# A change to a kernel

A Trainium2 kernel in raw Bass. Each change is traced through the code before it is run; then its result is given, and at the end why.

## The inputs

From the reference program:

~~~python
D_MODEL = 1024
BATCH = 1
SEQ = 512
DEPTH = 1
GRID_W = 64
CTX_LEN = 256
N_ADA = 6
DIFF_HEADS = 8
DIFF_DH = 64
Q_W = 2 * DIFF_HEADS * DIFF_DH
K_W = 2 * DIFF_HEADS * DIFF_DH
V_W = DIFF_HEADS * 2 * DIFF_DH
ATTN_OUT = V_W
Q_BLK = 128
ROPE_BASE = 10000.0
SGU_CHUNK = 128
SGU_GROUPS = 8
SGU_W = 1024
SGU_GROUP_W = SGU_W // SGU_GROUPS
Z_W = 2 * SGU_W
GATE_W = 2 * D_MODEL
IN_W = Q_W + K_W + V_W + Z_W + GATE_W
PEER_HEADS = 8
PEER_N_KEYS = 128
PEER_N_EXPERTS = PEER_N_KEYS * PEER_N_KEYS
PEER_TOPK = 16
PEER_PK_DIM = 128
PEER_Q_DIM = 2 * PEER_PK_DIM
PEER_BLK = 128
RMS_EPS = 1e-6
DEPTH_2 = 2
N_MIXERS = 2
RWKV_HEAD = 64
RWKV_HEADS = D_MODEL // RWKV_HEAD
DECAY_LORA = 64
AAA_LORA = 64
MV_LORA = 32
GATE_LORA = 160
GN_EPS = 64e-5
N_RWKV_BRANCHES = 6
ATT_HEADS = 16
QK_HEAD = 64
V_HEAD = 64
Q_LORA = 256
KV_LORA = 128
IDX_HEADS = 8
IDX_DIM = 64
TOPK_MAX = 256
Q_BLOCK = 128
DSA_IN = Q_LORA + KV_LORA + IDX_DIM + IDX_HEADS
REL_BUCKETS = 32
REL_MAX_DIST = 128
def setup_inputs(seed=0):
    out = dict(first_inputs(seed))
    for name, value in second_inputs(seed + 1).items():
        if name != "x":
            out[name + "_2"] = value
    return out
def setup_inputs(seed=0):
    import zlib
    import numpy as np
    out = dict(_drawn_inputs(seed))
    spreads = {}
    factors = {'g_pre_mix': 4.968,
     'g_post_mix': 6.045,
     'g_post_ffn': 8.0,
     'b_gate': 8.0,
     'lambda_q1': 4.087,
     'lambda_q2': 8.0,
     'lambda_k2': 3.921,
     'subln_g': 7.364,
     'sgu_ln_g': 7.849,
     'sgu_ln_b': 7.892,
     'sgu_b': 7.763,
     'rwkv_w1_2': 5.348,
     'rwkv_w2_2': 5.242,
     'rwkv_a0_2': 5.475,
     'rwkv_k_k_2': 8.0,
     'rwkv_k_a_2': 5.014,
     'rwkv_lnx_g_2': 8.0,
     'rwkv_lnx_b_2': 8.0,
     'dsa_q_norm_g_2': 8.0,
     'dsa_kv_norm_g_2': 8.0,
     'dsa_kidx_g_2': 8.0,
     'dsa_kidx_b_2': 8.0,
     'ffn_conv_b_2': 5.959}
    for name, (base, spread) in spreads.items():
        noise = np.random.default_rng([zlib.crc32(name.encode()), seed]).standard_normal(out[name].shape)
        drawn = base * np.exp(spread * noise) if base else spread * noise
        out[name] = __import__('jax').numpy.asarray(drawn.astype(out[name].dtype))
    for name, factor in factors.items():
        out[name] = (out[name] * factor).astype(out[name].dtype)
    return out
~~~

## The kernel

This version passes the check below. Parts that the changes do not touch are left out, as marked.

~~~python
from contextlib import ExitStack, contextmanager
import numpy as np
import concourse.bass as bass
from concourse import mybir
F32 = mybir.dt.float32
F32R = mybir.dt.float32r
U32 = mybir.dt.uint32
BF16 = mybir.dt.bfloat16
ALU = mybir.AluOpType
ACT = mybir.ActivationFunctionType
AX = mybir.AxisListType
P = 128
# ... lines 13 to 15 left out
KD = D // P
# ... lines 17 to 35 left out
        first = min([SEM_BASE, *(sem.num for sem in also)])
        nc.all_engine_barrier(sems_to_clear=range(first, SEM_BASE + len(names)))
def gather_semaphores(nc, ctx, table, slots):
    first = GATHER_BASE[table]
# ... lines 40 to 43 left out
    def __call__(self, ins, wait=True):
# ... lines 45 to 52 left out
        return ctx.enter_context(nc.sbuf_tensor(name, shape, dt, allow_name_mangling=True))
    def ps(name, shape, dt=F32):
        return ctx.enter_context(nc.psum_tensor(name, shape, dt, allow_name_mangling=True))
# ... lines 56 to 68 left out
def split_pair(nc, ctx, name, tokens=T):
    sb, _ = tensors(nc, ctx)
    return tuple(sb(f"{name}_{part}", [P, KD, tokens], F32R) for part in ("hi", "lo"))
def split_lo(dve, split, i, acc, hi_done, copied):
    cols = slice(i * P, (i + 1) * P)
    dve.wait_ge(hi_done, i + 1)
    dve.tensor_tensor(split[1][:, :, cols], acc[:, i % 2], split[0][:, :, cols].bitcast(F32), ALU.subtract).then_inc(copied, 1)
EARLY = 3
def diff_attention(nc, d, split, kept, kept_loaded, branch):
    VH = 8
    KT = LK // P
    SCALE = DH ** -0.5
# ... lines 81 to 84 left out
    with phase(nc, "small_loaded", "turned", "turn_copied",
               "lam_summed", "lam_exp", "turn_out", "v_loaded", "shared_done", "scores_done", "min_done", "exp_done",
               "probs_done", "probs_turned", "probs_copied", "o_done", "o_copied", "squared", "rooted", "rows_done",
               "o_turned", "o_hi", "o_out", "branch_loaded", "branch_hi", "branch_lo", "pool_steps", "dve_steps") as (
# ... lines 89 to 91 left out
            dve_steps), ExitStack() as ctx:
# ... lines 93 to 127 left out
        with nc.Block() as block:
# ... lines 129 to 199 left out
            def _(act):
                def copy_o(m):
                    h, i = divmod(m, TT)
                    act.wait_ge(o_done, m + 1)
                    act.activation(o[:, i, h * P:(h + 1) * P], out, ACT.Copy, scale=rs[:, 0, m:m + 1]).then_inc(o_copied, 1)
                for n in range(0, len(order), 2):
                    what, i = order[n]
                    act.wait_ge(turned, n + 1)
                    act.activation(tile_of(what, i)[1], turned_out(n), ACT.Copy,
                                   scale=-SCALE if what == "q" else 1.0).then_inc(turn_copied, 1)
                act.wait_ge(lam_summed, 1)
                act.activation(lam[:, 2:4], lam[:, 0:2], ACT.Exp).then_inc(lam_exp, 1)
                for n in range(N + PV):
# ... lines 213 to 218 left out
                    if 1 <= n <= N:
# ... lines 220 to 223 left out
                        for c in range(2):
                            act.activation(e[:, m % 2, c], logits(m)[:, c, :], ACT.Exp, bias=st[:, m, c:c + 1], scale=-1.0,
# ... lines 226 to 229 left out
                for k in range(EARLY):
                    act.activation(bh[:, k], braw[:, k], ACT.Copy, scale=bcols[:, 1:2]).then_inc(branch_hi, 1)
# ... lines 232 to 235 left out
            def _(dve):
                step = Steps(dve, dve_steps)
# ... lines 238 to 251 left out
                step(dve.tensor_tensor(lam[:, 4:5], lam[:, 3:4], lam[:, 2:3], ALU.subtract))
                step(dve.tensor_scalar(lam[:, 5:6], lam[:, 4:5], -0.2, None, ALU.add))
                def combine(m):
                    dve.wait_ge(exp_done, 2 * m + 2)
                    step(dve.reciprocal(rs[:, :, m], st[:, m, 2:4]))
# ... lines 257 to 289 left out
                def branch_rest(k):
                    dve.wait_ge(branch_hi, k + 1)
                    dve.scalar_tensor_tensor(bl[:, k], braw[:, k], bcols[:, 1:2], bh[:, k].bitcast(F32), ALU.mult,
                                             ALU.subtract).then_inc(branch_lo, 1)
# ... lines 294 to 299 left out
                for i in range(TT):
                    at = slice(i * P, (i + 1) * P)
                    dve.wait_ge(o_hi, i + 1)
                    dve.tensor_tensor(split[1][:, :, at], row_turn(i), split[0][:, :, at].bitcast(F32),
                                      ALU.subtract).then_inc(o_out, 1)
def input_products(nc, d, kept, kept_loaded):
# ... lines 306 to 311 left out
    before = [sum(tiles[:b]) for b in range(NB + 1)]
# ... lines 313 to 318 left out
    with phase(nc, "r0_loaded", "r1_loaded", "r2_loaded", "r3_loaded", "r4_loaded", "r5_loaded", "r6_loaded", "r7_loaded",
# ... lines 320 to 326 left out
               "pool_steps", "dve_steps") as (
# ... lines 328 to 335 left out
            pool_steps, dve_steps), ExitStack() as ctx:
# ... lines 337 to 426 left out
        with nc.Block() as block:
# ... lines 428 to 583 left out
            def _(act):
# ... lines 585 to 589 left out
                def scale_rows(n):
                    i = row_order[n]
                    act.wait_ge(row_rooted, n + 1)
                    act.activation(rows[:, i], rows[:, i], ACT.Copy, scale=rstd[:, i:i + 1]).then_inc(row_scaled, 1)
                def split_h(u, k):
                    act.activation(h[0][:, k, side(u)], xT[:, k, side(u)], ACT.Identity, bias=vec[:, k, u:u + 1],
                                   scale=gain[:, k, u:u + 1]).then_inc(h_hi, 1)
# ... lines 597 to 599 left out
                for n, i in enumerate(row_order):
# ... lines 601 to 603 left out
                    act.activation(junk, rows[:, i], ACT.Square, scale=D ** -0.5, accum_out=ss[:, i:i + 1]).then_inc(squared, 1)
# ... lines 605 to 649 left out
            def _(pool):
# ... lines 651 to 656 left out
                for n in range(NB * KD):
                    pool.wait_ge(w_hi, n + 1)
                    pool.tensor_tensor(wl[:, n % RING], raw[:, n % RING], wh[:, n % RING].bitcast(F32),
                                       ALU.subtract).then_inc(w_lo, 1)
# ... lines 661 to 665 left out
            def _(dve):
                step = Steps(dve, dve_steps)
# ... lines 668 to 707 left out
                def lower_h(u, k):
# ... lines 709 to 712 left out
                    dve.tensor_tensor(h[1][:, k, side(u)], at, h[0][:, k, side(u)].bitcast(F32), ALU.subtract).then_inc(h_lo, 1)
# ... lines 714 to 751 left out
                for i in range(TT):
                    v = z[:, i, D:2 * D]
                    dve.wait_ge(averaged, i + 1)
                    step(dve.scalar_tensor_tensor(v, v, mv[:, i, 0:1], gv[:], ALU.subtract, ALU.mult))
# ... lines 756 to 770 left out
                for i in range(TT):
                    at = slice(i * P, (i + 1) * P)
                    dve.wait_ge(hi_done, i + 1)
                    dve.tensor_tensor(s[1][:, :, at], turn(i), s[0][:, :, at].bitcast(F32), ALU.subtract).then_inc(lo_done, 1)
# ... lines 775 to 785 left out
def mix_and_query(nc, d, x, branch, keys_in, keys_loaded):
    CR, QB = 16, 4
    with phase(nc, "a0_loaded", "a1_loaded", "a2_loaded", "a3_loaded", "o0_loaded", "o1_loaded", "c0_loaded", "c1_loaded", "c2_loaded",
               "c3_loaded", "a_hi", "a_lo", "o_hi", "o_lo", "c_hi", "c_lo", "gates_loaded", "x0_loaded", "x1_loaded", "x2_loaded",
               "vec_loaded", "a_done", "o_done", "c_used", "c_done", "combined", "rows_ready", "turned", "hi_done", "lo_done",
               "summed", "rooted", "y_read", "x_done", "x0_stored", "x1_stored", "x2_stored", "x3_stored", "out_ready", "q0_stored", "q1_stored", "q2_stored", "q3_stored",
               "row_kept", "pool_steps", "dve_steps") as (
# ... lines 793 to 795 left out
            summed, rooted, y_read, x_done, x0_stored, x1_stored, x2_stored, x3_stored, out_ready, q0_stored, q1_stored, q2_stored, q3_stored,
            row_kept, pool_steps, dve_steps), ExitStack() as ctx:
# ... lines 798 to 849 left out
        with nc.Block() as block:
            @block.sync
            def _(sp):
# ... lines 853 to 876 left out
                def store_q(n):
                    b, t = divmod(n, TT)
                    sp.wait_ge(out_ready, n + 1)
# ... lines 880 to 936 left out
            def _(pe):
# ... lines 938 to 1004 left out
                for b in range(1, QB):
                    for t in range(TT):
                        n = b * TT + t
                        if b == 1:
                            if t < 2:
                                pe.wait_ge(out_ready, t + 1)
                            else:
                                pe.wait_ge(lo_done, TT + 3)
                        elif b == 2:
                            if t < 2:
                                pe.wait_ge(out_ready, 2 + t + 1)
                            else:
                                pe.wait_ge(lo_done, TT + 4)
                        else:
                            pe.wait_ge(out_ready, TT + t + 1)
                        query(b, t)
            @block.scalar
            def _(act):
                def a_split(k):
                    m = k - EARLY
                    act.wait_ge(a_loaded[m % 4], 16 * (m // 4 + 1))
                    act.activation(ah[:, k], araw[:, m % 4], ACT.Copy, scale=sub).then_inc(a_hi, 1)
# ... lines 1027 to 1043 left out
                def square_y(i):
# ... lines 1045 to 1047 left out
                    act.activation(halves(junk[:]), pair(O[i]), ACT.Square, scale=D ** -0.5,
                                   accum_out=st[:, i, 0:1]).then_inc(summed, 1)
                def square_x(i):
                    act.wait_ge(x_done, i + 1)
                    act.wait_ge(summed, 2 * i + 1)
                    act.activation(junk[:], xs[i][:], ACT.Square, scale=D ** -0.5, accum_out=st[:, i, 2:3]).then_inc(summed, 1)
                def copy_q(n):
# ... lines 1055 to 1061 left out
                    act.activation(stage[:, n % 4], query_bank(b, t), ACT.Copy).then_inc(out_ready, 1)
# ... lines 1063 to 1108 left out
            def _(pool):
                steps = Steps(pool, pool_steps)
                roots = 0
                def o_rest(k):
                    pool.wait_ge(o_hi, k + 1)
                    pool.tensor_tensor(ol[:, k], raw[:, k % 2], oh[:, k].bitcast(F32), ALU.subtract).then_inc(o_lo, 1)
                def c_rest(n):
                    pool.wait_ge(c_hi, n + 1)
                    pool.tensor_tensor(cl[:, n % CR], craw[:, n % 4], ch[:, n % CR].bitcast(F32), ALU.subtract).then_inc(c_lo, 1)
# ... lines 1118 to 1144 left out
            def _(dve):
                step = Steps(dve, dve_steps)
# ... lines 1147 to 1156 left out
                def copy_lo(n, i, j):
                    dve.wait_ge(hi_done, j + 1)
                    dve.tensor_tensor(xl[:, :, tok(i)], turn(n), xh[:, :, tok(i)].bitcast(F32), ALU.subtract).then_inc(lo_done, 1)
# ... lines 1160 to 1174 left out
                for k in range(EARLY, KD):
                    m = k - EARLY
                    dve.wait_ge(a_hi, m + 1)
                    dve.scalar_tensor_tensor(al[:, k], araw[:, m % 4], sub, ah[:, k].bitcast(F32), ALU.mult,
                                             ALU.subtract).then_inc(a_lo, 1)
# ... lines 1180 to 1225 left out
def expert_scores(nc, d, x, ut, ut_loaded, total, picked, weight, n_loaded, keyed, first):
# ... lines 1227 to 1239 left out
    with phase(nc, "u0_loaded", "u1_loaded", "u2_loaded", "u3_loaded", "u_hi", "u_lo", "h_done", "gelu_done",
# ... lines 1241 to 1243 left out
               "exp_done", "sel_ready", "sel_turned", "sel_copied", "pool_steps", "dve_steps",
# ... lines 1245 to 1250 left out
            exp_done, sel_ready, sel_turned, sel_copied, pool_steps, dve_steps,
# ... lines 1252 to 1304 left out
        with nc.Block() as block:
# ... lines 1306 to 1311 left out
                def step(at, n):
                    sp.wait_ge(u_lo, at + 1)
                    load_u(at + SLOTS, n % SLOTS)
                    store(at - LATE, n - LATE)
# ... lines 1316 to 1411 left out
            def _(act):
# ... lines 1413 to 1422 left out
                def square(i, part):
                    act.wait_ge(loaded[i], 16)
                    for g in SQUARES[part]:
                        if i * SEG + g >= 2:
                            act.wait_ge(squared, i * SEG + g - 1)
                        act.activation(junk[:, g % 2, :], q[:, i % 2, g, :], ACT.Square, scale=NK ** -0.5,
# ... lines 1429 to 1441 left out
                def softmax_exp(i):
                    act.wait_ge(maxed, i + 1)
                    act.activation(best[:, i % 2], best[:, i % 2], ACT.Exp).then_inc(exp_done, 1)
                def scale_hot(group, m):
                    act.wait_ge(half_hot, group + 1)
                    for t in range(GP):
                        at = bass.ds(group * GT + t, 1)
                        act.activation(a[:, m % GR, t, :], a[:, m % GR, t, :], ACT.Copy, scale=sel[:, 2, at]).then_inc(a_ready, 1)
# ... lines 1450 to 1525 left out
            def _(pool):
                steps = Steps(pool, pool_steps)
                def lo(at, n):
# ... lines 1529 to 1531 left out
                    pool.tensor_tensor(ul[:, n % SLOTS], ut[:, n % SLOTS], uh[:, n % SLOTS].bitcast(F32),
                                       ALU.subtract).then_inc(u_lo, 1)
# ... lines 1534 to 1560 left out
            def _(dve):
                step = Steps(dve, dve_steps)
                dve.wait_ge(u_hi, 1)
                dve.tensor_tensor(ul[:, 0], ut[:, 0], uh[:, 0].bitcast(F32), ALU.subtract).then_inc(u_lo, 1)
# ... lines 1565 to 1588 left out
                def lo(at):
                    dve.wait_ge(u_hi, at + 1)
                    dve.wait_ge(h_done, at - (SLOTS - 1))
                    dve.tensor_tensor(ul[:, at % SLOTS], ut[:, at % SLOTS], uh[:, at % SLOTS].bitcast(F32),
                                      ALU.subtract).then_inc(u_lo, 1)
# ... lines 1594 to 1609 left out
                def finish(i):
                    dve.wait_ge(exp_done, i + 1)
                    step(dve.tensor_reduce(tot[:], best[:, i % 2], AX.X, ALU.add))
                    step(dve.reciprocal(tot[:], tot[:]))
# ... lines 1614 to 1622 left out
                for i in range(TT):
# ... lines 1624 to 1643 left out
                    dve.tensor_tensor(top, top, tot[:].unsqueeze(2).to_broadcast([P, PH, TK]),
                                      ALU.subtract).then_inc(maxed, 1)
# ... lines 1646 to 1654 left out
                    step(dve.tensor_tensor(partf[:, 1], partf[:, 2], partf[:, 3], ALU.subtract))
# ... lines 1656 to 1696 left out
def expert_sums(nc, d, total, picked, weight, n_loaded, keyed, ready, next_in, next_loaded, rows_stored):
# ... lines 1698 to 1701 left out
    with phase(nc, "e0_loaded", "e1_loaded", "v0_loaded", "v1_loaded", "v_hi", "v_lo", "gated", "act_hi", "act_lo", "key_done",
               "out_done", "summed", "vec_loaded", "row0_loaded", "row1_loaded", "row2_loaded", "row3_loaded", "squared", "rooted",
               "rows_done", "turned", "copied", "pool_steps", "dve_steps", also=n_loaded) as (
            e0_loaded, e1_loaded, v0_loaded, v1_loaded, v_hi, v_lo, gated, act_hi, act_lo, key_done, out_done,
            summed, vec_loaded, row0_loaded, row1_loaded, row2_loaded, row3_loaded, squared, rooted,
            rows_done, turned, copied, pool_steps, dve_steps), ExitStack() as ctx:
# ... lines 1708 to 1735 left out
        with nc.Block() as block:
# ... lines 1737 to 1803 left out
            def _(act):
# ... lines 1805 to 1817 left out
                def square(i):
# ... lines 1819 to 1824 left out
                    act.activation(junk[:, i % 2], y_row(i), ACT.Square, scale=D ** -0.5, accum_out=st[:, i, 0:1]).then_inc(squared, 1)
# ... lines 1826 to 1838 left out
            def _(pool):
                steps = Steps(pool, pool_steps)
                steps(pool.memset(mhalf[:], -0.5))
                def parts():
                    pool.wait_ge(next_loaded, 64)
                    for first, count, what in ((0, 64, 3), (64, 64, 4), (128, 64, 5), (192, 64, 5), (256, 32, 5)):
                        cols = low[:, :, first:first + count]
                        part = shifted[:, :, first:first + count] if first < 256 else low[:, :, 288:320]
                        steps(pool.tensor_tensor(part, cols, mix[:, what].unsqueeze(2).to_broadcast([P, KD, count]), ALU.mult))
                        yield
                        steps(pool.tensor_tensor(cols, cols, part, ALU.subtract))
                        yield
                prepare = parts()
# ... lines 1852 to 1862 left out
            def _(dve):
                def body(at, loads, first):
                    for m in range(BODY):
# ... lines 1866 to 1874 left out
                        dve.tensor_tensor(vl[:, r], vt[:, u, c], vh[:, r].bitcast(F32), ALU.subtract).then_inc(v_lo, 1)
                        dve.wait_ge(act_hi, at + (m + 1))
                        dve.tensor_tensor(al[:, r], ag[:, r], ah[:, r].bitcast(F32), ALU.subtract).then_inc(act_lo, 1)
# ... lines 1878 to 1885 left out
                step = Steps(dve, dve_steps)
# ... lines 1887 to 1915 left out
def projected_ffn(nc, d, x, w, n, x_in, x_out, first, onward=None, onward_loaded=None, bias_stored=None):
# ... lines 1917 to 1926 left out
    with phase(nc, "p0_loaded", "p1_loaded", "p2_loaded", "p3_loaded", "p_hi", "p_lo", "rows_loaded", "vec_loaded", "tile_done",
               "dve_steps", "averaged", "rooted", "x_done", "turned", "hi_done", "lo_done", "pool_steps",
# ... lines 1929 to 1933 left out
            dve_steps, averaged, rooted, x_done, turned, hi_done, lo_done, pool_steps,
# ... lines 1935 to 1997 left out
        with nc.Block() as block:
# ... lines 1999 to 2151 left out
            def _(act):
# ... lines 2153 to 2169 left out
                with act.Fori(0, C // 2) as i:
                    for u in range(2):
                        act.wait_ge(h_done, i * 2 + u + 1)
                        for s in range(2):
                            act.wait_ge(up_done, i * 4 + 2 * u + s + 1)
                            ch = bass.ds(i * 2 + (u + s * C), 1)
                            act.activation(cv[:, u, s, :], up[:, u, s, :], ACT.Identity, bias=cb[:, ch],
                                           scale=cw[:, ch, 2]).then_inc(base_done, 1)
# ... lines 2178 to 2196 left out
                if onward:
# ... lines 2198 to 2201 left out
                    act.activation(fb[:, 0:W], acc[0:AH, 1, :], ACT.Copy, scale=-1.0).then_inc(bias_copied, 1)
                    act.activation(fb[:, W:BIAS], acc[0:AH, 3, 0:BIAS - W], ACT.Copy, scale=-1.0).then_inc(bias_copied, 1)
# ... lines 2204 to 2213 left out
            def _(pool):
                steps = Steps(pool, pool_steps)
                def split(b, u):
                    pool.wait_ge(w_hi, b + 1)
                    pool.tensor_tensor(wl[:, u], raw[:, u], wh[:, u].bitcast(F32), ALU.subtract).then_inc(w_lo, 1)
# ... lines 2219 to 2229 left out
                for b in range(2, DB):
                    pool.wait_ge(w_hi, C + b + 1)
                    hi, lo = slot(b)
                    pool.tensor_tensor(lo, raw[:, b % 2], hi.bitcast(F32), ALU.subtract).then_inc(w_lo, 1)
# ... lines 2234 to 2241 left out
            def _(dve):
                step = Steps(dve, dve_steps)
# ... lines 2244 to 2250 left out
                def finish(j, i, averaged, rooted, out):
                    dve.wait_ge(averaged, i + 1)
                    step(dve.scalar_tensor_tensor(xr[:, i], xr[:, i], mv[:, j, i, 0:1], gv[:], ALU.subtract, ALU.mult))
                    dve.wait_ge(rooted, i + 1)
                    dve.scalar_tensor_tensor(xr[:, i], xr[:, i], rs[:, j, i:i + 1], bv[:], ALU.mult, ALU.add).then_inc(out, 1)
                def copy_lo(i):
                    dve.wait_ge(hi_done, i + 1)
                    dve.tensor_tensor(xl[:, :, tok(i)], turn(i), xh[:, :, tok(i)].bitcast(F32), ALU.subtract).then_inc(lo_done, 1)
                for k in range(SPLIT, KD):
                    dve.wait_ge(p_hi, k - SPLIT + 1)
                    dve.tensor_tensor(pl[:, k], ring[:, k % RING], ph[:, k].bitcast(F32), ALU.subtract).then_inc(p_lo, 1)
# ... lines 2262 to 2278 left out
                with dve.Fori(0, C // 2) as i:
                    for u in range(2):
# ... lines 2281 to 2294 left out
                        dve.tensor_tensor(hl[:, chunk, :].rearrange("p o t -> p (o t)"), h[:, u],
                                          hh[:, chunk, :].bitcast(F32).rearrange("p o t -> p (o t)"),
                                          ALU.subtract).then_inc(h_lo, 1)
# ... lines 2298 to 2301 left out
                if onward:
                    dve.wait_ge(win_loaded, 32)
                    for i in range(TT):
# ... lines 2305 to 2317 left out
                        step(dve.tensor_scalar(ki, ki, mv3[:, i, 0:1], rt3[:, i, 2:3], ALU.subtract, ALU.mult))
# ... lines 2319 to 2325 left out
LOG_DECAY = -float(np.exp(-0.5))
def rwkv_inputs(nc, d, given, low_loaded, rows_stored, carried, gates, stored, slot_loaded, masks_loaded):
    LOW = (slice(0, 128), slice(256, 320), slice(128, 256))
    RANKS = {3: slice(0, 64), 4: slice(64, P)}
    ROWS = (slice(0, 64), slice(64, P), slice(0, P), slice(0, P))
    ORDER = (4, 3, 1, 0, 2, 5)
    AT = {n: j for j, n in enumerate(ORDER)}
    SPLIT = (1, 0, 2)
# ... lines 2334 to 2343 stand in the diff
            sb("ri_shim_given", [P, 32])
            raw1 = sb("ri_raw1", [P, 3, KD, P], low_parts)
            wh1 = sb("ri_wh1", [P, 3, KD, P], F32R)
            rows = [sb(name, shape) for name, shape in (("ri_t1", [P, T]), ("ri_t2", [P, T]), ("ri_ones", [P, P]))]
            sb("ri_shim_ones", [P, 16])
            rows += [sb("ri_w0", [P, 2, KD]), sb("ri_cols", [P, 3, KD])]
# ... lines 2350 to 2365 left out
        with ExitStack() as own:
            raw_parts, xw, _, _, _, (small_raw, _, _) = laid_out(tensors(nc, own)[0], F32)
        low_parts, xlow, wh, xh, (t1, t2, ones, w0, cols, mid, mid_parts, work), (small_lo, wu, small_hi) = laid_out(sb, F32R)
# ... lines 2369 to 2376 left out
        r, k_, dec, a = (work[:, n, :] for n in range(4))
        v = work[:, 4:6]
        arbk = work[:, 6:10]
        kk, kn, first, c, cp, rc, nrm = (work[:, n, :] for n in range(10, 17))
        sq, b = t1, t2
        acc = ps("ri_acc", [P, 6, T])
# ... lines 2383 to 2389 stand in the diff
                return odd[:, what]
            return even[:, what] if what < 2 else even_v[:]
        def raw(u, what):
            return side(raw_parts, u, what)
        def wl(u, what):
            return side(low_parts, u, what)
# ... lines 2396 to 2399 left out
        def parts(n, count):
            return 1 + 5 * n + count
        with nc.Block() as block:
            @block.sync
            def _(sp):
                def load(n):
# ... lines 2406 to 2409 left out
                    sp.dma_start(small_raw[u][0:64], d["w2"][:, at]).then_inc(w_loaded[u], 16)
                    sp.dma_start(small_raw[u][64:P], d["a2"][:, at]).then_inc(w_loaded[u], 16)
                    sp.dma_start(wu[u][:, 0], d["g2"][0:P, at]).then_inc(w_loaded[u], 16)
                    for i in range(4):
                        sp.dma_start(wu[u][i * 32:i * 32 + 32, 1], d["g2"][P:160, at]).then_inc(w_loaded[u], 16)
                def rows(name, n):
                    return name[n * P:(n + 1) * P, :]
                def store_arbk(n, done):
                    sp.wait_ge(parts_done, parts(n, 4))
                    sp.dma_start(d["arbk"][n], arbk).then_inc(done, 16)
                def store(n):
                    u = n % 2
                    sp.wait_ge(out_ready, n + 1)
# ... lines 2423 to 2434 left out
                for n in range(KD - 2):
                    sp.wait_ge(bank_done, copies(n, 5))
                    load(n + 2)
                    store_arbk(n, arbk_stored)
# ... lines 2439 to 2443 left out
                sp.wait_ge(arbk_stored, 16 * 2)
# ... lines 2445 to 2449 left out
                store_arbk(KD - 2, arbk_stored)
# ... lines 2451 to 2455 left out
            def _(pe):
# ... lines 2457 to 2466 left out
                pe.wait_ge(last_copied, 3)
                pe.matmul(acc[:, 5, :], eye, work[0:64, 16, :], start=True, stop=True).then_inc(low_done, 1)
                pe.wait_ge(mid_lo, 1)
# ... lines 2470 to 2472 left out
                for n in range(KD):
                    u = n % 2
                    pe.wait_ge(w_loaded[u], 16 * LOADS * (n // 2 + 1))
                    for j, what in enumerate(ORDER):
                        if n:
                            pe.wait_ge(copied, copies(n - 1, what))
                        elif what == 5:
                            pe.wait_ge(low_ready, 3)
                            pe.wait_ge(mid_lo, 3)
                        if what < 3:
                            pe.wait_ge(w_hi, splits(n, what))
                            pe.wait_ge(w_lo, splits(n, what))
                            for k in range(KD):
                                if n == 0:
                                    pe.wait_ge(x_hi, NTH[what] * KD + k + 1)
                                    pe.wait_ge(x_lo, NTH[what] * KD + k + 1)
# ... lines 2489 to 2497 left out
                        elif what == 5:
                            pe.matmul(acc[:, j, :], wu[u][:, 0], mid[:], start=True, stop=False)
                            mm = pe.matmul(acc[:, j, :], small_hi[u][:, 1], last_parts, start=False, stop=True)
                        else:
                            if what == 4:
                                pe.wait_ge(small_parts, 2 * n + 2)
                            rank = RANKS[what]
                            mm = product3(pe, acc[:, j, :], (small_hi[u][rank, 0], small_lo[u][rank]),
# ... lines 2506 to 2511 left out
            def _(act):
# ... lines 2513 to 2516 left out
                def split_small(n):
                    u = n % 2
                    act.wait_ge(w_loaded[u], 16 * LOADS * (n // 2 + 1))
                    act.activation(small_hi[u][:, 0], small_raw[u][:], ACT.Copy).then_inc(small_his, 1)
                    act.activation(small_hi[u][:, 1], wu[u][:, 1], ACT.Copy).then_inc(small_his, 1)
# ... lines 2522 to 2527 left out
                for s, what in enumerate(SPLIT):
# ... lines 2529 to 2532 left out
                    if s == 0:
# ... lines 2534 to 2536 left out
                        act.activation(low_hi, work[:, 16, :], ACT.Copy).then_inc(mid_hi, 1)
                        split_small(0)
                    elif s == 1:
                        act.wait_ge(mid_lo, 1)
                        act.wait_ge(low_done, 2)
                        act.activation(work[0:32, 16, :], acc[0:32, 5, :], ACT.Copy).then_inc(last_copied, 1)
                        act.activation(work[32:64, 16, 1:T], acc[32:64, 5, 0:T - 1], ACT.Copy).then_inc(last_copied, 1)
                        act.activation(work[32:64, 16, 0:1], acc[32:64, 5, 0:1], ACT.Copy, scale=0.0).then_inc(last_copied, 1)
# ... lines 2545 to 2547 left out
                act.activation(last_parts, work[:, 16, :], ACT.Copy).then_inc(mid_hi, 1)
                act.wait_ge(small_loaded, 48)
                for n in range(KD):
                    u = n % 2
                    for j, what in enumerate(ORDER):
                        act.wait_ge(bank_done, copies(n, what))
                        if what == 4 and n:
                            act.wait_ge(unit_steps, 2 * n)
                        if what == 2 and n >= 2:
                            act.wait_ge(stored[u], 16 * STORES * (n // 2))
                        if what == 0 and n:
                            act.wait_ge(parts_done, parts(n - 1, 4))
                        if what in (3, 4):
                            out = dec if what == 3 else a
                            ins = act.activation(out, acc[:, j, :], ACT.Sigmoid, bias=w0[:, what - 3, n:n + 1])
# ... lines 2563 to 2574 stand in the diff
                            ins = act.activation(dest, acc[:, j, :], ACT.Copy)
                            if what == 1:
                                if n == 0:
                                    act.wait_ge(x_lo, 3 * KD)
                                ins = act.activation(kk, acc[:, j, :], ACT.Copy, scale=cols[:, 0, n:n + 1])
                        ins.then_inc(copied, 1)
                        if what == 1:
# ... lines 2582 to 2585 left out
                            if n == 0:
# ... lines 2587 to 2589 left out
                                act.wait_ge(mid_lo, 3)
# ... lines 2591 to 2599 left out
            def _(dve):
                dve.wait_ge(low_loaded, 64)
                dve.tensor_scalar(dx[:, :, 0:1], x[:, :, 0:1], -1.0, None, ALU.mult).then_inc(mix_steps, 1)
                def difference(k):
                    dve.tensor_tensor(dx[:, k, 1:T], x[:, k, 0:T - 1], x[:, k, 1:T], ALU.subtract).then_inc(mix_steps, 1)
                def mixture(what, k):
                    dve.scalar_tensor_tensor(xin[what][:, k], dx[:, k], mix[:, what, k:k + 1], x[:, k], ALU.mult,
                                             ALU.add).then_inc(mixed, 1)
                def lower_w(n, what):
# ... lines 2609 to 2621 stand in the diff
                        dve.wait_ge(rows_stored, 16 * TT)
                    for k in range(KD):
                        if s == 0 and k + 1 < KD:
                            difference(k + 1)
                        if s == 0:
                            dve.wait_ge(mix_steps, k + 2)
# ... lines 2628 to 2631 left out
                    for k in range(KD):
                        dve.wait_ge(x_hi, s * KD + k + 1)
                        dve.tensor_tensor(xl[what][:, k], xin[what][:, k], xhi[what][:, k].bitcast(F32),
                                          ALU.subtract).then_inc(x_lo, 1)
                    if s < len(SPLIT) - 1:
                        lower_w(0, what)
# ... lines 2638 to 2644 stand in the diff
                dve.wait_ge(small_loaded, 48)
                dve.wait_ge(mixed, 3 * KD)
# ... lines 2647 to 2653 stand in the diff
                dve.wait_ge(parts_done, 1)
                def bonus_of(n):
                    u = n % 2
                    if n >= 2:
                        dve.wait_ge(stored[u], 16 * STORES * (n // 2))
                    dve.wait_ge(copied, copies(n, 5))
                    dve.wait_ge(rk_summed, n + 1)
                    dve.tensor_tensor(bonus[:, u], two[:, 1, :], v[:, u], ALU.mult).then_inc(parts_done, 1)
                    dve.wait_ge(parts_done, 5 * n + 7 if n + 1 < KD else parts(n, 5))
                    dve.sem_inc(bonus_done, 1)
                for n in range(KD):
                    q = slice(n, n + 1)
                    base = n * KS
                    steps = 0
                    def step(ins, wait=True):
                        nonlocal steps
                        ins.then_inc(dve_steps, 1)
                        steps += 1
                        if wait:
                            dve.wait_ge(dve_steps, base + steps)
                    def ready(what):
                        dve.wait_ge(copied, copies(n, what))
                    ready(4)
                    if n:
                        dve.wait_ge(parts_done, parts(n - 1, 4))
                    step(dve.tensor_scalar(t2[:], a, -1.0, cols[:, 1, q], ALU.add, ALU.mult), wait=False)
                    ready(3)
# ... lines 2681 to 2689 stand in the diff
                    step(dve.scalar_tensor_tensor(kn, t2[:], 1.0, k_, ALU.add, ALU.mult))
                    if n:
                        dve.wait_ge(arbk_stored, 16 * n)
                    dve.tensor_tensor(arbk[:, 3], kn, rc, ALU.mult).then_inc(parts_done, 1)
                    if n:
                        bonus_of(n - 1)
# ... lines 2696 to 2702 stand in the diff
                    dve.tensor_tensor(kk, kk, nrm, ALU.mult).then_inc(unit_steps, 1)
                    dve.wait_ge(unit_steps, n * 2 + 1)
                    dve.sem_inc(nrm_used, 1)
                    dve.scalar_tensor_tensor(arbk[:, 0], kk, -1.0, cp, ALU.mult, ALU.mult).then_inc(parts_done, 1)
                    dve.tensor_tensor(b[:], kk, a, ALU.mult).then_inc(unit_steps, 1)
                    dve.wait_ge(unit_steps, n * 2 + 2)
                    dve.tensor_tensor(arbk[:, 2], b[:], rc, ALU.mult).then_inc(parts_done, 1)
# ... lines 2710 to 2716 stand in the diff
                    assert steps == KS, steps
                bonus_of(KD - 1)
            @block.gpsimd
            def _(pool):
                def gated(n):
                    u = n % 2
                    pool.wait_ge(bonus_done, n + 1)
                    pool.tensor_tensor(bonus[:, u], bonus[:, u], norm[:, 1, n:n + 1].to_broadcast([P, T]), ALU.add).then_inc(bonus_steps, 1)
                    pool.wait_ge(bonus_steps, n * 2 + 1)
# ... lines 2726 to 2734 stand in the diff
    with phase(nc, "slot2_loaded", "slot3_loaded", "ba_done", "ba_masked",
               "ka_done", "ka_masked", "lv_done", "v_copied", "ab_done", "ab_copied", "k_done", "k_copied", "x_steps", "x_ready",
               "xt_steps", "xt_ready", "em_ready", "w_done", "w_copied", "d_done", "x_added", "mv_done", "mv_copied", "az_done",
               "az_copied", "rg_done", "r_ready", "y_ready", "yh_done", "g_ready", "h_ready", "gate_steps", "gate_stored") as (
            slot2_loaded, slot3_loaded, ba_done, ba_masked, ka_done, ka_masked,
# ... lines 2740 to 3120 left out
def rwkv_scan(nc, d, gt, hs, pc, consts, r, y, split, first):
    HQ = KD // 2
    CEN = 2
    with phase(nc, "late_loaded", "y_done", "y_added", "s_done", "s_ready", "centred", "squared", "var_done", "rooted",
               "inverted", "spread", "divided", "gated", "out_ready", "hi_done", "lo_done", "copied", "cleared", "first_hi", "first_lo") as (
            late_loaded, y_done, y_added, s_done, s_ready, centred, squared, var_done, rooted, inverted, spread,
            divided, gated, out_ready, hi_done, lo_done, copied, cleared, first_hi, first_lo), ExitStack() as ctx:
# ... lines 3128 to 3150 left out
        with nc.Block() as block:
# ... lines 3152 to 3214 left out
            def _(act):
# ... lines 3216 to 3218 left out
                for e in range(1, NC_ + 5):
                    o = e - 5
                    if o >= 0:
                        act.wait_ge(out_ready, o + 1)
# ... lines 3223 to 3240 left out
            def _(dve):
# ... lines 3242 to 3249 left out
                for e in range(1, NC_ + 5):
# ... lines 3251 to 3265 left out
                    if 0 <= v < NC_:
                        dve.wait_ge(rooted, v + 1)
                        dve.reciprocal(dev[:, v % 2], dev[:, v % 2]).then_inc(inverted, 1)
                    if 0 <= o < NC_:
# ... lines 3270 to 3274 left out
                        dve.tensor_tensor(of(y, o), of(y, o), of(bonus, o), ALU.add).then_inc(out_ready, 1)
                    if e in (5, 6):
                        dve.wait_ge(first_hi, e - 4)
                        dve.tensor_tensor(pl[:, e - 5], ring[:, e - 5], ph[:, e - 5].bitcast(F32), ALU.subtract).then_inc(first_lo, 1)
                    o = e - 5
                    if o >= 0:
                        dve.wait_ge(hi_done, o + 1)
                        dve.tensor_tensor(of(split[1], o), of(y, o), of(split[0], o).bitcast(F32),
                                          ALU.subtract).then_inc(lo_done, 1)
# ... lines 3284 to 3299 left out
def sparse_projections(nc, d, o, onward, loaded):
    with phase(nc, "bank_done", "act_copied", "dve_copied", "handed") as (bank_done, act_copied, dve_copied, handed), ExitStack() as ctx:
# ... lines 3302 to 3315 left out
        with nc.Block() as block:
            @block.tensor
            def _(pe):
                pe.wait_ge(loaded, 64)
                for n, (parts, _, _) in enumerate(outs):
                    if n >= 4:
                        pe.wait_ge((act_copied, dve_copied)[n % 2], n // 2 - 1)
                    for j, (lhs, rhs) in enumerate(parts):
                        mm = pe.matmul(op[:, n % 4, :], lhs, rhs, start=(j == 0), stop=(j == len(parts) - 1))
                    mm.then_inc(bank_done, 1)
            @block.scalar
            def _(act):
                act.activation(o["kiT"][:], kiT[:], ACT.Copy).then_inc(handed, 1)
                for n in range(0, len(outs), 2):
                    act.wait_ge(bank_done, n + 1)
                    act.activation(outs[n][1], op[:, n % 4, :], ACT.Copy, scale=outs[n][2]).then_inc(act_copied, 1)
# ... lines 3332 to 3337 left out
def sparse_attention(nc, d, o, split, bias_stored, first):
# ... lines 3339 to 3348 left out
    with phase(nc, "bias_loaded", "ident_loaded", "index_done", "relu_done", "scored", "cleared", "causal", "chosen", "masked",
               "bias_ready", "s_done", "logits_done", "exp_done", "p_turned", "p_copied", "o_done", "o_scaled", "o_turned",
               "hi_done", "o_out", "dve_steps") as (
            bias_loaded, ident_loaded, index_done, relu_done, scored, cleared, causal, chosen, masked,
            bias_ready, s_done, logits_done, exp_done, p_turned, p_copied, o_done, o_scaled, o_turned,
            hi_done, o_out, dve_steps), ExitStack() as ctx:
# ... lines 3355 to 3371 left out
        with nc.Block() as block:
# ... lines 3373 to 3451 left out
            def _(dve):
                step = Steps(dve, dve_steps)
# ... lines 3454 to 3482 left out
                def scale_o(m):
                    h, i = job(m)
                    dve.wait_ge(o_done, m + 1)
                    step(dve.reciprocal(rs[:, m:m + 1], st[:, m, 1:2]))
# ... lines 3487 to 3509 left out
            def _(act):
# ... lines 3511 to 3516 left out
                for n in range(N + TURN):
# ... lines 3518 to 3523 left out
                    if n < N:
# ... lines 3525 to 3527 left out
                        act.activation(e[:, n % SL, 0:width(n)], lg[:, n % SL, 0:width(n)], ACT.Exp, bias=st[:, n, 0:1], scale=-1.0,
# ... lines 3529 to 3578 left out
        first = [ctx.enter_context(nc.semaphore(f"first_{n}_loaded", num=FIRST_BASE + i)) for i, n in enumerate(("gates", "values"))]
# ... lines 3580 to 3617 left out
        first = first_slices(nc, late, "fo", FIRST_SPLIT)
# ... lines 3619 to 3622 left out
        first = first_slices(nc, late, "fs", 0)
# ... lines 3624 to 3705 left out
~~~

## The check

Each version is built for the chip and then run in the instruction-level simulator with its race detector on. The run must end, and the outputs must be finite and agree with the reference within bounds. A version can fail by a data race, a semaphore race, a deadlock, NaN or inf, wrong values, a read of memory that it has not written, or a refusal by the build. The simulator fills memory that was never written with NaN and refuses most reads of bytes that still belong to an earlier tile.

## Change 1, to the kernel above

~~~diff
--- before.py
+++ after.py
@@ -2334,10 +2334,10 @@
     NTH = {what: s for s, what in enumerate(SPLIT)}
     with phase(nc, "small_loaded", "ones_loaded", "w0_loaded", "w1_loaded", "w_hi", "w_lo", "mixed", "x_hi", "x_lo", "low_done", "low_ready",
                "bank_done", "copied", "decay_step", "squared", "summed", "rooted", "nrm_used", "rk_done", "rk_summed", "out_ready",
-               "arbk_stored", "mix_steps", "dve_steps", "unit_steps", "parts_done", "bonus_done", "bonus_steps", "last_copied", "mid_hi", "mid_lo", "small_his", "small_parts", "inverse_step") as (
+               "arbk_stored", "mix_steps", "dve_steps", "unit_steps", "parts_done", "bonus_done", "bonus_steps", "last_copied", "mid_hi", "mid_lo", "small_his", "small_parts") as (
             small_loaded, ones_loaded, w0_loaded, w1_loaded, w_hi, w_lo, mixed, x_hi, x_lo, low_done, low_ready,
             bank_done, copied, decay_step, squared, summed, rooted, nrm_used, rk_done, rk_summed, out_ready,
-            arbk_stored, mix_steps, dve_steps, unit_steps, parts_done, bonus_done, bonus_steps, last_copied, mid_hi, mid_lo, small_his, small_parts, inverse_step), ExitStack() as ctx:
+            arbk_stored, mix_steps, dve_steps, unit_steps, parts_done, bonus_done, bonus_steps, last_copied, mid_hi, mid_lo, small_his, small_parts), ExitStack() as ctx:
         sb, ps = tensors(nc, ctx)
         x, low, mix, _, shifted = given
         def laid_out(sb, low_parts):
@@ -2383,7 +2383,7 @@
         two = ps("ri_two", [P, 2, T])
         w_loaded = (w0_loaded, w1_loaded)
         STORES, LOADS = 3, 10
-        KS = 12
+        KS = 10
         def side(part, u, what):
             even, even_v, odd = part
             if u:
@@ -2563,12 +2563,6 @@
                             if what == 3:
                                 ins.then_inc(decay_step, 1)
                                 act.wait_ge(decay_step, n + 1)
-                                if n:
-                                    act.wait_ge(parts_done, parts(n - 1, 3))
-                                else:
-                                    act.wait_ge(x_lo, 3 * KD)
-                                act.activation(rc, dec, ACT.Exp, scale=-LOG_DECAY).then_inc(inverse_step, 1)
-                                act.wait_ge(inverse_step, n + 1)
                                 ins = act.activation(out, out, ACT.Exp, scale=LOG_DECAY)
                         else:
                             dest = {0: r, 1: k_, 2: v[:, u], 5: gate[:, u]}[what]
@@ -2609,13 +2603,6 @@
                     u = n % 2
                     dve.wait_ge(w_hi, splits(n, what))
                     dve.tensor_tensor(wl(u, what), raw(u, what), wh[u][:, what].bitcast(F32), ALU.subtract).then_inc(w_lo, 1)
-                def lower_small(n):
-                    u = n % 2
-                    dve.wait_ge(small_his, 2 * n + 2)
-                    dve.tensor_tensor(small_lo[u][:], small_raw[u][:], small_hi[u][:, 0].bitcast(F32),
-                                      ALU.subtract).then_inc(small_parts, 1)
-                    dve.tensor_tensor(small_hi[u][64:P, 1], wu[u][64:P, 1], small_hi[u][64:P, 1].bitcast(F32),
-                                      ALU.subtract).then_inc(small_parts, 1)
                 difference(0)
                 for s, what in enumerate(SPLIT):
                     if s == 1:
@@ -2638,7 +2625,6 @@
                     if s == 0:
                         dve.wait_ge(mid_hi, 1)
                         dve.tensor_tensor(low_lo, work[:, 16, :], low_hi.bitcast(F32), ALU.subtract).then_inc(mid_lo, 1)
-                        lower_small(0)
                 dve.wait_ge(mid_hi, 2)
                 for at in (slice(32, 64), slice(96, P)):
                     dve.tensor_tensor(last_parts[at], work[at, 16, :], last_parts[at].bitcast(F32), ALU.subtract).then_inc(mid_lo, 1)
@@ -2647,7 +2633,7 @@
                 dve.wait_ge(x_lo, 3 * KD)
                 def by_chunk(t):
                     return t.rearrange("p (e t) -> p e t", t=RC)
-                cp64, c64, dec64, rc64, first64 = by_chunk(cp), by_chunk(c), by_chunk(dec), by_chunk(rc), by_chunk(first)
+                cp64, c64, dec64, first64 = by_chunk(cp), by_chunk(c), by_chunk(dec), by_chunk(first)
                 dve.memset(first, 0.0).then_inc(mix_steps, 1)
                 dve.wait_ge(mix_steps, KD + 2)
                 dve.memset(cp, 1.0).then_inc(parts_done, 1)
@@ -2681,9 +2667,7 @@
                     step(dve.tensor_copy(first64[:, :, 0:1], dec64[:, :, 0:1]))
                     step(dve.memset(dec64[:, :, 0:1], 0.0))
                     step(dve.tensor_tensor_scan(c, dec, first, 0.0, ALU.mult, ALU.add))
-                    step(dve.tensor_copy(first64[:, :, 0:1], rc64[:, :, 0:1]))
-                    step(dve.memset(rc64[:, :, 0:1], 0.0))
-                    step(dve.tensor_tensor_scan(rc, rc, first, 0.0, ALU.mult, ALU.add), wait=False)
+                    step(dve.reciprocal(rc, c), wait=False)
                     step(dve.tensor_copy(cp64[:, :, 1:RC], c64[:, :, 0:RC - 1]), wait=False)
                     step(dve.tensor_copy(pc[:, q, :].rearrange("p o e -> p (o e)"), c64[:, :, RC - 1]))
                     ready(1)
@@ -2696,7 +2680,6 @@
                     else:
                         for what in SPLIT:
                             lower_w(1, what)
-                        lower_small(1)
                     dve.wait_ge(rooted, n + 1)
                     step(dve.tensor_scalar(nrm, nrm, 1e-12, None, ALU.max))
                     step(dve.reciprocal(nrm, nrm))
@@ -2710,7 +2693,6 @@
                     if 0 < n < KD - 1:
                         for what in SPLIT:
                             lower_w(n + 1, what)
-                        lower_small(n + 1)
                     ready(0)
                     dve.scalar_tensor_tensor(t1[:], r, cols[:, 2, q], kn, ALU.mult, ALU.mult).then_inc(rk_done, 1)
                     dve.tensor_tensor(arbk[:, 1], r, c, ALU.mult).then_inc(parts_done, 1)
@@ -2726,9 +2708,23 @@
                     pool.tensor_tensor(bonus[:, u], bonus[:, u], gate[:, u], ALU.mult).then_inc(bonus_steps, 1)
                     pool.wait_ge(bonus_steps, n * 2 + 2)
                     pool.tensor_tensor(gate[:, u], gate[:, u], norm[:, 0, n:n + 1].to_broadcast([P, T]), ALU.mult).then_inc(out_ready, 1)
+                def lower_small(n):
+                    u = n % 2
+                    pool.wait_ge(small_his, 2 * n + 2)
+                    pool.tensor_tensor(small_lo[u][:], small_raw[u][:], small_hi[u][:, 0].bitcast(F32),
+                                       ALU.subtract).then_inc(small_parts, 1)
+                    pool.wait_ge(small_parts, 2 * n + 1)
+                    pool.tensor_tensor(small_hi[u][64:P, 1], wu[u][64:P, 1], small_hi[u][64:P, 1].bitcast(F32),
+                                       ALU.subtract).then_inc(small_parts, 1)
+                    pool.wait_ge(small_parts, 2 * n + 2)
+                lower_small(0)
+                lower_small(1)
                 pool.wait_ge(small_loaded, 48)
                 for n in range(KD - 1):
                     gated(n)
+                    if n + 2 < KD:
+                        pool.wait_ge(out_ready, n + 1)
+                        lower_small(n + 2)
 def rwkv_chunks(nc, d, gt, hs, carried, gates, stored, slot_loaded, masks_loaded, r_all, y_all):
     LEVELS = 5
     SLOTS = 4
~~~

### Trace

1. Hunks in order.
   - Phase names: `inverse_step` leaves both the name list and the tuple.
   - `KS` goes from 12 to 10.
   - ACT, `what == 3`: the waits on `parts_done`/`x_lo`, the Exp into `rc` and the wait on `inverse_step` go.
   - DVE: `lower_small` and its three kinds of call go.
   - `rc64` goes, and two copies/memsets plus a scan on `rc` become `step(dve.reciprocal(rc, c), wait=False)`.
   - Pool: `lower_small` appears, called for 0 and 1 before the `small_loaded` wait, then for n + 2 after `gated(n)`. It touches `small_lo`, `small_hi`, `small_raw`, `wu`, `small_his`, `small_parts`, `out_ready`.

2. Names. `inverse_step` was incremented and awaited only in the removed ACT lines. It was last in both lists, so the remaining order still matches. `rc64` is used only in removed lines.

3. `KS` against the assert. The steps after the change are: t2 (1), first64 copy (2), dec64 memset (3), scan c (4), reciprocal rc (5), cp64 copy (6), pc copy (7), kn (8), nrm max (9), nrm reciprocal (10). That is 10, and the assert holds. Before it was 12, that is 10 - 1 + 3. `base` is 0, 10, ..., so the waits meet exact counts.

4. Is `c` finished before the reciprocal reads it? The scan's `step` has the default `wait=True`, so `dve.wait_ge(dve_steps, base + 4)` stands before it. The next reader of `rc` is `arbk[:, 3]`, after the kn step, which waits for base + 8. All eight increments are needed for that value, so the unwaited reciprocal has landed. The Trainium skill's VectorE page warns that a same-engine read-after-write needs such a wait, and it is present.

5. Is the old `rc` still being read? Its readers at n-1 are `arbk[:, 3]` and `arbk[:, 2]`. The parts counts are: memset 1; n = 0 gives 2, 3, 4, 5; n = 1 gives arbk3 6, bonus 7, arbk0 8, arbk2 9, arbk1 10. At the top of iteration 1 DVE waits for `parts(0, 4)` = 5, and at n = 2 for 10, so both readers are past. At n = 0 the removed ACT line waited for `x_lo`, presumably for shared bytes. DVE now writes `rc` after its own `dve.wait_ge(x_lo, 3 * KD)`. That closes it.

6. Values. `c` is the running product of dec within a chunk: the first column gets dec through `first`, and dec there is 0. Each dec is exp(-0.6065·sigmoid), at least 0.545. `RC` is not printed; even at 64 steps the least product is about exp(-38.8) = 1e-17, whose reciprocal 7e16 is an ordinary fp32 number. The old scan multiplied exp(+0.6065·sigmoid) and gave the same quantity. `c` is never zero, so no inf arises. The reciprocal is a DVE operation on SBUF fp32, legal here as it is for `nrm`.

7. The removed ACT wait `parts(n - 1, 3)` might have protected other ACT writes. Each is taken in turn.
   - `dec` at n: its DVE readers at n-1 (first64 copy, scan) were step-waited. ACT waits for `unit_steps` 2n at `what == 4`, which comes earlier in ORDER, and that increment is issued after them.
   - `k_`: read by kn, step-waited before the same increment.
   - `kk`: read at n-1 by `arbk[:, 0]` and by `b`. The `b` operation carries the increment to 2n. `arbk[:, 0]` increments only `parts_done`, with no explicit wait between it and `b`.

8. Does `b`'s completion imply that `arbk[:, 0]` has read `kk`? `b` is the later instruction on the same queue. The skill's PSUM page calls the VectorE queue strict FIFO, and its VectorE page has the next operation start only once the previous pipe empties; a held start is not promised for every pair. Both are full-width [P, T] streams, and `b` must finish its whole stream before the increment, so `arbk[:, 0]` has consumed its inputs before. Afterwards ACT still passes `bank_done` for 3 and 1 before touching `kk`. The remaining doubt is how strictly the detector counts an earlier same-engine read as covered. This is the thinnest point.

9. `kk` at n = 0 keeps its own `act.wait_ge(x_lo, 3 * KD)`. Decay: Sigmoid increments `decay_step`, ACT waits for n + 1, then the in-place Exp carries `copied`. `ready(3)` thus still sees the final dec.

10. Pool `lower_small` operands. Both tensor_tensor operations lie in SBUF, fp32/F32R with F32R output, the same form as Pool's existing splits. The slice 64:P starts at partition 64. Nothing is in PSUM. `small_raw` and `small_lo` come from the same position of the two `laid_out` results, so the first subtract appears to be in place: element-aligned, each core on its own partitions.

11. Sources of the bytes. ACT `split_small(n)` waits for `w_loaded[u]`, reads `small_raw` and `wu`, and increments `small_his` twice. Pool waits for 2n + 2: 2 for n = 0, 4 for n = 1, 2·KD for the last. Both ACT reads of `small_raw` and `wu` are done before Pool writes, and the DMA's data is ordered through ACT.

12. Reuse of slot u. `load(n + 2)` waits for `bank_done` at `copies(n, 5)`. PE reached those products only after `small_parts` >= 2n + 2, meaning Pool's reads of `small_raw[u]` and `wu[u]` had ended and PE's reads of `small_lo[u]`, `small_hi[u]` are complete too. Pool's write for n + 2 needs `small_his` 2n + 6, which needs that load. Nothing overlaps.

13. `small_parts` has one producer, Pool, with a wait after each increment: 1, 2, 3, 4, ... PE waits for 2n + 2. No other engine increments it, so no wait can be met by the wrong one.

14. Can the Pool order deadlock? Pool runs low(0), low(1), gated(0), low(2), gated(1), low(3), and so on.
    - Start: low(1) needs `small_his` 4. The old DVE called `lower_small(1)` in iteration 0 before waiting for `rooted` 1, so ACT produces it without needing that iteration to finish. The ACT call itself is left out.
    - Middle, n = 3: PE `what == 4` needs `small_parts` 8, hence gated(1), hence `bonus_done` 2, which DVE gives in iteration 2 after kn. The old code needed `lower_small(3)` on DVE in iteration 2 after `arbk[:, 2]`, a point later than `bonus_of(1)`. So the DVE requirement has become weaker.
    - Added need: gated(1)'s three Pool operations, on operands already copied (`copied` at `copies(1, 5)` was awaited by DVE), plus low(2), earlier on Pool and needed by PE already.
    - Last: n = KD - 3 calls low(KD - 1), and n = KD - 2 skips. Every index 0..KD-1 is lowered once.

15. `pool.wait_ge(out_ready, n + 1)` waits for Pool's own nth `gated` increment, exact and satisfied. SP's store can read it at the same time without harm. `norm` is read after `small_loaded` 48, which still precedes `gated(0)`. `stored[u]` at ACT `what == 2` needs gated(n-2), which precedes low(n) on Pool, so no ring closes.

16. Weighing. The counts agree, the moved work keeps one producer, and slot reuse is fenced. The riskiest access is ACT's write of `kk` against DVE's `arbk[:, 0]` read, now covered by `act.wait_ge(unit_steps, 2 * n)` and the queue order of DVE. If that were refused, it would be a data race. The forecast is a pass.

Verdict before the run: it passes the check (chance of passing: 86 in 100).

### Result

The version passed the check.

## Why change 1 passed

A near version failed with a data race:

~~~text
RaceCondition: Serialization hazard (Pool instruction with Q7 core 4 reading SBUF partitions 64-79 then Pool instruction with Q7 core 0 reading SBUF partitions 64-79): the earlier instruction is Pool instruction #576 and engine Pool is only synchronized with Pool instructions through #575 when the current instruction issues; two Q7 cores both reading, or both writing, the same 16 SBUF partitions at the same time can corrupt data and hang the Pool engine (seen on trn2 hardware). Make the Pool engine wait for the earlier instruction's completion before it issues the current one.
Earlier instruction:
[cut]
~~~

From that version to this one:

~~~diff
--- before.py
+++ after.py
@@ -2714,6 +2714,8 @@
                     pool.tensor_tensor(small_lo[u][:], small_raw[u][:], small_hi[u][:, 0].bitcast(F32),
                                        ALU.subtract).then_inc(small_parts, 1)
+                    pool.wait_ge(small_parts, 2 * n + 1)
                     pool.tensor_tensor(small_hi[u][64:P, 1], wu[u][64:P, 1], small_hi[u][64:P, 1].bitcast(F32),
                                        ALU.subtract).then_inc(small_parts, 1)
+                    pool.wait_ge(small_parts, 2 * n + 2)
                 lower_small(0)
                 lower_small(1)
@@ -2722,4 +2724,5 @@
                     gated(n)
                     if n + 2 < KD:
+                        pool.wait_ge(out_ready, n + 1)
                         lower_small(n + 2)
 def rwkv_chunks(nc, d, gt, hs, carried, gates, stored, slot_loaded, masks_loaded, r_all, y_all):
~~~

The place where this version could most easily have broken is the move of `lower_small` from DVE to Pool. Its second `tensor_tensor` works on `[64:P]`, its first on all partitions. By the message, the Q7 cores are counted from the operand's start partition, so core 0 of an instruction starting at 64 takes partitions 64-79, which core 4 takes in a full-height instruction. Consecutive Pool instructions do not hold the cores together, so two cores may read the same 16 partitions at once.

Three waits were added here, and the first keeps the pair inside `lower_small` right. `pool.wait_ge(small_parts, 2 * n + 1)` stands between the full-height subtract and the `[64:P]` one. `pool.wait_ge(small_parts, 2 * n + 2)` stands between the `[64:P]` one and the next full-height instruction. `pool.wait_ge(out_ready, n + 1)` completes the last instruction of `gated(n)` before `lower_small(n + 2)`.

The near version lacks exactly these lines. Its message names core 4 then core 0, both reading partitions 64-79, with Pool synchronized only through #575 and the earlier instruction being #576. Likely that is the pair inside one `lower_small`, full-height then `[64:P]`; the operand names are cut. The rule comes from the message; the Trainium skill's GPSIMD page supports the part that consecutive Pool instructions are no barrier between cores.

On a chip. No chip run of this version is shown, and a pass in the simulator leaves that open.

The trace in hindsight. The trace missed the hazard that decides the near version. Step 10 says "each core on its own partitions" of the first subtract, where it holds, and notes that the slice `64:P` starts at partition 64 without asking which cores serve it; for the `[64:P]` subtract core 0 works on 64-79, core 4's share in the full-height one. Step 13 lists the two `small_parts` waits but uses them only for counting, and step 15 calls the `out_ready` wait "exact and satisfied" without its purpose. Step 8 left open whether `b` covers the `kk` read of `arbk[:, 0]`; the pass settles that for the checker. The ten steps of `KS` recount correctly, as do parts 2 to 10. Steps 5 and 10 guess at shared or in-place bytes, step 6 at `RC`, and step 14 rests on a left-out ACT call.

To carry over. When work moves to Pool and consecutive instructions start at different partitions, map each operand's cores from its own start partition and check for a completion wait between them.
